# A change to a kernel

A Trainium2 kernel in raw Bass for eight cores. Each change is traced through the code before it is run; then its result is given, and at the end why.

## The inputs

From the reference program:

~~~python
D_MODEL = 2048
BATCH = 1
SEQ = 512
DEPTH = 1
D_RNN = 2048
RNN_BLOCKS = 16
RNN_BLOCK = D_RNN // RNN_BLOCKS
RNN_CONV = 4
LRU_C = 8.0
D_CONV = 2048
CONF_WIDTH = 31
MEM_LEN = 256
XA_HEADS = 4
XA_HEAD_DIM = D_MODEL // XA_HEADS
N_KEYS = 128
N_EXPERTS = N_KEYS * N_KEYS
PEER_HEADS = 8
PEER_KEY_DIM = 128
PEER_HALF = PEER_KEY_DIM // 2
PEER_TOPK = 16
PEER_HK = PEER_HEADS * PEER_TOPK
PEER_TOKEN_BLOCK = 128
DN_ALPHA = (2 * DEPTH) ** 0.25
DN_BETA = (8 * DEPTH) ** -0.25
LN_EPS = 1e-5
IN_WIDTH = 2 * D_RNN + 2 * D_CONV + 2 * D_MODEL
IN_SPLITS = (D_RNN, 2 * D_RNN, 2 * D_RNN + D_CONV, 2 * D_RNN + 2 * D_CONV, 2 * D_RNN + 2 * D_CONV + D_MODEL)
kernel_name = 'hybrid_rglru_conformer_peer_deepnorm'
~~~

The reference program's inputs, by name, type and shape, before any split over the cores:

~~~text
x: float32 [1, 512, 2048]
mem: float32 [1, 256, 2048]
w_in: float32 [1, 2048, 12288]
b_in: float32 [1, 12288]
rnn_conv_w: float32 [1, 4, 2048]
rnn_conv_b: float32 [1, 2048]
rnn_w_a: float32 [1, 16, 128, 128]
rnn_b_a: float32 [1, 2048]
rnn_w_x: float32 [1, 16, 128, 128]
rnn_b_x: float32 [1, 2048]
rnn_lambda: float32 [1, 2048]
w_rnn_out: float32 [1, 2048, 2048]
conf_dw_w: float32 [1, 31, 2048]
conf_dw_b: float32 [1, 2048]
conf_ln_g: float32 [1, 2048]
conf_ln_b: float32 [1, 2048]
w_conf_out: float32 [1, 2048, 2048]
b_conf_out: float32 [1, 2048]
w_mix_out: float32 [1, 2048, 2048]
ln1_g: float32 [1, 2048]
ln1_b: float32 [1, 2048]
xa_w_q: float32 [1, 2048, 2048]
xa_w_k: float32 [1, 2048, 2048]
xa_w_v: float32 [1, 2048, 2048]
xa_w_o: float32 [1, 2048, 2048]
ln2_g: float32 [1, 2048]
ln2_b: float32 [1, 2048]
peer_w_q: float32 [1, 2048, 1024]
peer_sub_keys: float32 [1, 2, 128, 64]
peer_u: float32 [1, 16384, 2048]
peer_v: float32 [1, 16384, 2048]
ln3_g: float32 [1, 2048]
ln3_b: float32 [1, 2048]
~~~

## The kernel

This version passes the check below. Parts that the changes do not touch are left out, as marked.

~~~python
from contextlib import ExitStack
import concourse.bass as bass
from concourse import mybir
F32 = mybir.dt.float32
F32R = mybir.dt.float32r
U32 = mybir.dt.uint32
ACT = mybir.ActivationFunctionType
ALU = mybir.AluOpType
AX_X = mybir.AxisListType.X
CORES = 8
P = 128
D = 2048
HALF = D // 2
SEQ = 512
OWN = SEQ // CORES
KC = D // P
HK = KC // 2
BANK = 512
M = 256
RNN_K, CONF_K = 4, 31
WIN = 96
HALO = WIN - OWN
HEADS, HD = 4, 512
HC = HD // P
PH, NK, TOPK, PKH = 8, 128, 16, 64
# ... lines 26 to 28 left out
GELU_C = 0.7978845608028654
GELU_A = 0.044715
COLS = {}
# ... lines 32 to 34 left out
    COLS[_name] = _n
    _n += _w
NCOLS = _n
IDENT, PAIRS, ONES, DIAG, STACK = range(5)
ROWS = ("b_cg", "b_ca", "b_grnn", "b_gconf", "b_out")
LN_ROWS = ("g1", "be1", "g2", "be2", "g3", "be3")
NLN = len(LN_ROWS)
SLOTS_ALL = 13
PARTS = PHH
QUADS = OWN // PARTS
QUAD = P // PARTS
# ... lines 46 to 53 stand in the diff
class Count:
    def __init__(self, sem, known):
        self.sem, self.known, self.values = sem, known, {}
    def mark(self, name):
        assert name not in self.values, name
        self.values[name] = len(self.values) + 1
        return 1
# ... lines 61 to 77 stand in the diff
LATER = [(n, k) for n in ("mix", "q") for k in range(KC)] + [("k", c) for c in HEAD_CHUNKS]
LATER += [(n, k) for n in ("v", "xo", "pq") for k in range(HK if n == "pq" else KC)]
def load_order():
    order = []
    for q, t in enumerate(FIRST):
        order += [("xw", q), t]
    order += [("xr", 0)]
    for c, tiles in enumerate(SLOTS):
        for i, t in enumerate(tiles):
            order.append(t)
# ... lines 88 to 90 left out
def program(nc, dram, known):
    top = ExitStack()
    counts = {}
    with top:
        def sb(name, shape, dt=F32, ctx=top):
            return ctx.enter_context(nc.sbuf_tensor(name, shape, dt))
        def sem(name):
            return top.enter_context(nc.semaphore(name))
        def count(name):
            counts[name] = Count(sem(name), known.get(name) if known else None)
            return counts[name]
        psum = top.enter_context(nc.psum_tensor("psum", [P, 8, BANK], F32))
        def pair(p):
            return psum[:, 2 * p:2 * p + 2, :].rearrange("p b n -> p (b n)")
        consts = sb("consts", [P, 5 * P])
        square = [consts[:, k * P:(k + 1) * P] for k in range(5)]
        vec = sb("vec", [P, NCOLS])
# ... lines 108 to 114 left out
        xres = sb("residual", [P, HALF])
        cwin = sb("conf_window", [P, KC * WIN])
        hown = sb("h_own", [P, HALF])
        actx = ExitStack()
        xc = sb("lru_conv", [P, SEQ], ctx=actx)
        r1 = {i: sb(f"conv{i}", [P, HALF], ctx=actx) for i in range(4)}
        xp = sb("lru_padded", [P, RNN_K - 1 + SEQ], ctx=actx)
        la, ix, av, tv, sq = (sb(f"lru_{n}", [P, SEQ], ctx=actx) for n in ("la", "ix", "a", "tanh", "root"))
        gw = sb("lru_gates", [P, 2 * GATES], ctx=actx)
        mask = sb("mask", [P, SEQ], ctx=actx)
# ... lines 125 to 160 left out
        t1, t2, gfm = tm
        sp = [cst[:, k * KC:(k + 1) * KC] for k in range(8)]
        *cst_sum, conf_mean, conf_sd = (cstat[:, k * OWN:(k + 1) * OWN] for k in range(4))
        cwq, keys = cwin[:, 0:HALF], cwin[:, HALF:HALF + 2 * NK]
        qk_tm = [t1, hown]
        cand, eq, junk = cwq, hown, [t1, t2]
# ... lines 167 to 175 stand in the diff
        def slots_of(name, k=0):
            v = vec[:, COLS[name] + k * KC:COLS[name] + (k + 1) * KC]
            return v.unsqueeze(2).to_broadcast([P, KC, OWN])
        def by_slot(v):
            return v.rearrange("p (s t) -> p s t", t=OWN)
        V, A, E, G = count("vector_done"), count("scalar_done"), count("tensor_done"), count("pool_done")
        tile_used = count("tile_used")
# ... lines 183 to 187 left out
        row_in = {n: sem(f"in_{n}") for n in ("b_cg0", "b_cg1", "b_ca0", "b_ca1") + ROWS[2:]}
# ... lines 189 to 192 left out
        before = {}
# ... lines 194 to 200 left out
        def tile(t):
            return ring[place[t]]
# ... lines 203 to 207 left out
        def load_row(eng, name, dst):
            if name[:-1] in row_names:
                src = dram["rows"][ROWS.index(name[:-1])]
                k = int(name[-1])
                for n, start, w in ((OWN, 0, BANK), (HALO, BANK, M)):
                    for b in range(P // n):
                        part = src[k * HALF + b * w:k * HALF + (b + 1) * w]
                        eng.dma_start(dst[b * n:(b + 1) * n, start:start + w], part.unsqueeze(0).to_broadcast([n, w]))\
                           .then_inc(row_in[name], 16)
                return
            src = dram["rows"][ROWS.index(name)]
            for k in range(2):
                eng.dma_start(dst[k * OWN:(k + 1) * OWN, :],
                              src[k * HALF:(k + 1) * HALF].unsqueeze(0).to_broadcast([OWN, HALF]))\
                   .then_inc(row_in[name], 16)
        with nc.Block() as block:
            @block.sync
            def _(sp):
                def load(t):
                    if t[0] == "xw":
                        sp.dma_start(x[:, t[1] * D:(t[1] + 1) * D], dram["xw"][t[1]]).then_inc(x_in[t[1]], 16)
                        return
                    if before[t] is not None:
                        sp.wait_ge(tile_used.sem, tile_used.at(before[t]))
                    n = dram[t[0]].shape[-1]
                    sp.dma_start(tile(t)[:, 0:n], dram[t[0]][t[1]]).then_inc(loaded[place[t]], 16)
                def load_gates(c):
                    i = c // GATE_PAIR
                    if i > 1:
# ... lines 237 to 243 stand in the diff
                        sp.dma_start(vec[:, :], dram["vecs"]).then_inc(vec_in, 16)
                        sp.dma_start(mask[:, :], dram["mask"].to_broadcast([P, SEQ])).then_inc(mask_in, 16)
                        sp.dma_start(consts[:, :], dram["consts"]).then_inc(const_in, 16)
                        load_gates(0)
                        load_gates(GATE_PAIR)
                    if t == ("rnn", KC - 1):
                        sp.wait_ge(tile_used.sem, tile_used.at(("xr", KC - 1)))
                        sp.dma_start(mem[:, :].rearrange("p (m n) -> p m n", m=2),
                                     dram["mem"].rearrange("(m p) n -> p m n", p=P)).then_inc(mem_in, 16)
# ... lines 253 to 260 stand in the diff
                        sp.dma_start(keys, dram["keys"]).then_inc(keys_in, 16)
                sp.wait_ge(A.sem, A.at("x2_hi"))
                sp.wait_ge(V.sem, V.at("x2_lo"))
                for part, src in enumerate((x2_hi, x2_lo)):
                    for k in range(2):
                        sp.dma_start(x_rows[part * OWN:(part + 1) * OWN, k * HALF:(k + 1) * HALF].bitcast(F32),
                                     src[k * OWN:(k + 1) * OWN, :].bitcast(F32)).then_inc(rows_moved, 16)
                for b in range(2):
                    sp.wait_ge(V.sem, V.at(f"ln3_x{b}"))
                    sp.dma_start(dram["out"][:, b * BANK:(b + 1) * BANK], xres[:, b * BANK:(b + 1) * BANK])\
                      .then_inc(out_sent, 16)
                sp.wait_ge(out_sent, 32)
            @block.gpsimd
# ... lines 274 to 293 stand in the diff
                for g in range(PARTS):
                    pool.memset(wide_e[g][:, :], 0.0).then_inc(G.sem, G.mark(f"wide_e{g}"))
                    pool.memset(wide_g[g][:, :], 0.0).then_inc(G.sem, G.mark(f"wide_g{g}"))
                pool.iota(iota_u[:, :], [[1, TOPK]], base=0, channel_multiplier=0).then_inc(G.sem, G.mark("iota"))
                for g in range(2 * OWN):
                    if g < OWN and g % QUADS == 0:
                        pool.wait_ge(V.sem, V.at(f"rows{g // QUADS}"))
                    if g < SLOTS_ALL:
                        pool.wait_ge(tile_used.sem, tile_used.at(last[g]))
                    else:
                        old = g - SLOTS_ALL
                        if old < OWN:
                            pool.wait_ge(V.sem, V.at(f"dot{old}_1"))
# ... lines 307 to 313 left out
            def _(pe):
                def square_tile(p, lhs, t, first, last, w=HALF):
# ... lines 316 to 321 left out
                    ins.then_inc(tile_used.sem, tile_used.mark(t))
                def window_tile(t):
# ... lines 324 to 335 left out
                    ins.then_inc(tile_used.sem, tile_used.mark(t))
                def transposes(name, src, p, halves_of=None):
                    for j in range(HK):
                        if halves_of and j % 4 == 0:
                            pe.wait_ge(V.sem, V.at(f"{halves_of}{j // 4}"))
                        ins = pe.transpose(psum[:, 2 * p + j // 4, (j % 4) * P:(j % 4 + 1) * P],
                                           src[:, j * P:(j + 1) * P], square[IDENT])
# ... lines 343 to 354 stand in the diff
                    pe.wait_ge(gw_in[c // GATE_PAIR % 2], 16 * (c // GATE_PAIR // 2 + 1))
                    pe.wait_ge(V.sem, V.at(f"conv{c}_{RNN_K - 1}"))
                    if c:
                        pe.wait_ge(A.sem, A.at(f"thi{c - 1}"))
                    for j in range(2):
                        start = (c % (2 * GATE_PAIR)) * 2 * P + j * P
                        ins = pe.matmul(psum[:, 2 + j, :], gw[:, start:start + P], xc[:, :], start=True, stop=True)
                    ins.then_inc(E.sem, E.mark(f"gates{c}"))
                def window_transposes(k):
                    pe.wait_ge(V.sem, V.at(f"c{k}"))
                    for to, start, matrix in ((win_own["cg"], 0, IDENT), (win_halo["cg"], BANK, DIAG)):
                        for j in range(to.shape[-1] // P):
                            ins = pe.matmul(to[:, j * P:(j + 1) * P], t2[:, start + j * P:start + (j + 1) * P],
                                            square[matrix], start=True, stop=True)
                    ins.then_inc(E.sem, E.mark(f"T_c{k}"))
                def conf_stat(i):
                    pe.wait_ge(V.sem, V.at(f"conf_sum{i}"))
                    pe.matmul(psum[:, 4 + i, 0:OWN], square[ONES], cst_sum[i], start=True, stop=True)\
                      .then_inc(E.sem, E.mark(f"conf_stat{i}"))
                def lru_out(k):
                    pe.wait_ge(V.sem, V.at("gconf"))
                    pe.wait_ge(V.sem, V.at("r_first" if k < HK else f"own{k}"))
                    square_tile(3, hown[:, at(k)], ("rnn", k), k == 0, k == KC - 1)
                for q, t in enumerate(FIRST):
                    pe.wait_ge(x_in[q], 16)
# ... lines 380 to 398 stand in the diff
                        if n in ("cg0", "ca0", "ca1"):
                            window_tile(t)
                        elif n == "cg1":
                            pe.wait_ge(A.sem, A.at("cwin0_1"))
                            window_tile(t)
                        elif n == "cfo":
                            pe.wait_ge(V.sem, V.at("conf_out"))
                            square_tile(2, r1[0][:, at(k)], t, k == 0, k == KC - 1)
                        elif n == "rnn":
                            lru_out(k)
                        else:
                            if n != "gr":
# ... lines 411 to 419 stand in the diff
                transposes("merged", t1, 2)
                pe.wait_ge(A.sem, A.at("merged_fm"))
                pe.wait_ge(V.sem, V.at("merged_fm"))
                def norm_row(n, i, p):
                    pe.wait_ge(ln_in, 32)
                    row = 2 * (n - 1) + i
                    for b in range(2):
                        ins = pe.matmul(psum[:, 2 * (p + i) + b, :], row_pick[:, row * P:(row + 1) * P],
# ... lines 428 to 436 left out
                for k in range(KC):
                    square_tile(3, t2[:, at(k)], ("mix", k), k == 0, k == KC - 1)
                    if k in (5, 7, 9, 11):
                        i = (k - 5) // 2
                        if i >= 2:
                            done = V if i % 2 else A
                            pe.wait_ge(done.sem, done.at(f"mem_t{i - 2}"))
# ... lines 444 to 588 left out
                for n in range(OWN):
# ... lines 590 to 597 left out
                    for k in range(2):
                        i = 2 * n + k
                        if i >= 3:
                            pe.wait_ge(V.sem, V.at(f"dot{(i - 3) // 2}_{(i - 3) % 2}"))
# ... lines 602 to 606 left out
                        ins.then_inc(E.sem, E.mark(f"row{n}_{k}"))
                pe.wait_ge(V.sem, V.at(f"dot{OWN - 1}_1"))
# ... lines 609 to 624 left out
            def _(act):
                def window_tanh(k):
                    act.wait_ge(V.sem, V.at(f"cg{k}"))
                    act.activation(t1[:, 0:BANK + M], t1[:, 0:BANK + M], ACT.Tanh, scale=0.5)\
                       .then_inc(A.sem, A.mark(f"th_c{k}"))
                def window_in(k):
                    act.wait_ge(E.sem, E.at(f"T_c{k}"))
                    for i, (n, src, w) in enumerate(((OWN, win_own["cg"], BANK), (HALO, win_halo["cg"], M))):
                        to = HALO if n == OWN else 0
                        win = cwin[:, :].rearrange("p (b j h t) -> p b j h t", b=P // n, h=2, t=WIN)
                        act.activation(win[:, :, :, k, to:to + n],
                                       src.rearrange("p (j b t) -> p b j t", b=P // n, t=n),
                                       ACT.Copy, scale=0.5).then_inc(A.sem, A.mark(f"cwin{k}_{i}"))
                def lru_first(c):
                    act.wait_ge(V.sem, V.at(f"xp{c}"))
                    if c:
                        act.wait_ge(V.sem, V.at(f"ix{c - 1}"))
                    act.activation(xc[:, :], xp[:, 0:SEQ], ACT.Identity, scale=col("rnn_w", c),
                                   bias=col("rnn_b", c)).then_inc(A.sem, A.mark(f"conv{c}_0"))
                def lru_second(c):
                    act.wait_ge(E.sem, E.at(f"gates{c}"))
                    if c:
                        act.wait_ge(V.sem, V.at(f"own{c - 1}"))
                    act.activation(la[:, :], psum[:, 2, :], ACT.Tanh, bias=half_b[:, c:c + 1], scale=0.5)\
                       .then_inc(A.sem, A.mark(f"thr{c}"))
                    act.activation(ix[:, :], psum[:, 3, :], ACT.Tanh, bias=half_b[:, KC + c:KC + c + 1], scale=0.5)\
                       .then_inc(A.sem, A.mark(f"thi{c}"))
                    act.wait_ge(V.sem, V.at(f"la{c}"))
                    act.activation(tv[:, :], la[:, :], ACT.Tanh, scale=decay[:, c:c + 1])\
                       .then_inc(A.sem, A.mark(f"tanh{c}"))
                    act.activation(sq[:, :], la[:, :], ACT.Exp, scale=decay[:, KC + c:KC + c + 1])\
                       .then_inc(A.sem, A.mark(f"a2{c}"))
                    act.activation(av[:, :], la[:, :], ACT.Exp, scale=decay[:, c:c + 1])\
                       .then_inc(A.sem, A.mark(f"a{c}"))
                    act.wait_ge(V.sem, V.at(f"m2{c}"))
                    act.activation(sq[:, :], sq[:, :], ACT.Sqrt, scale=-1.0).then_inc(A.sem, A.mark(f"root{c}"))
                def first_bank(name, dst, p, scale=1.0):
                    act.activation(dst[:, 0:BANK], psum[:, 2 * p, :], ACT.Copy, scale=scale)\
                       .then_inc(A.sem, A.mark(name))
                act.wait_ge(V.sem, V.at("sp_abs"))
                act.activation(sp[0], sp[1], ACT.Exp, scale=-1.0).then_inc(A.sem, A.mark("sp_exp"))
                act.wait_ge(V.sem, V.at("sp_w"))
# ... lines 667 to 708 stand in the diff
                           .then_inc(A.sem, A.mark("conf_sd"))
# ... lines 710 to 716 stand in the diff
                    act.wait_ge(V.sem, V.at(f"{name}_mean"))
                    act.activation(scratch, z, ACT.Square, bias=stat[:, 2:3], accum_out=stat[:, 1:2])\
                       .then_inc(A.sem, A.mark(f"{name}_sum1"))
# ... lines 720 to 722 left out
                for i in (0, 2):
                    act.wait_ge(E.sem, E.at(f"T_mem{i}"))
                    act.activation(mem_t[:, i * 4 * M:(i + 1) * 4 * M], pair(0), ACT.Copy)\
# ... lines 726 to 728 left out
                act.wait_ge(tile_used.sem, tile_used.at(("mix", KC - 1)))
                first_bank("x1_fm", t2, 0)
                act.wait_ge(tile_used.sem, tile_used.at(("q", KC - 1)))
# ... lines 732 to 734 left out
                def keys_out(j):
                    act.wait_ge(tile_used.sem, tile_used.at(("k", HEAD_CHUNKS[j * HC + HC - 1])))
# ... lines 737 to 752 left out
                def p_mem_in(g):
                    act.wait_ge(E.sem, E.at(f"pm{g}_0"))
                    act.activation(pm_t[:, g * D:g * D + HALF], pair(1), ACT.Copy).then_inc(A.sem, A.mark(f"pm{g}_0"))
# ... lines 756 to 768 left out
                act.wait_ge(tile_used.sem, tile_used.at(("v", HK - 1)))
# ... lines 770 to 774 left out
                act.wait_ge(tile_used.sem, tile_used.at(("xo", KC - 1)))
                first_bank("x2_fm", t2, 0)
                act.activation(x2_hi[:, :], xres[:, :], ACT.Copy).then_inc(A.sem, A.mark("x2_hi"))
# ... lines 778 to 780 left out
                act.wait_ge(tile_used.sem, tile_used.at(("pq", HK - 1)))
                act.activation(t1[:, P:BANK], psum[:, 3, P:], ACT.Copy).then_inc(A.sem, A.mark("pq_tm_others"))
# ... lines 783 to 788 left out
                for i in range(PARTS):
                    act.wait_ge(V.sem, V.at(f"arg{i}"))
                    g = slice(i * QUADS, (i + 1) * QUADS)
                    act.activation(poly[:, g], poly[:, g], ACT.Tanh, scale=GELU_C).then_inc(A.sem, A.mark(f"gelu{i}"))
                act.wait_ge(A.sem, A.at("root_table2"))
                act.activation(stat[:, 7:8], eps[:, :], ACT.Sqrt).then_inc(A.sem, A.mark("root_table3"))
                norm("ln3", 2, xres[:, :], t1[:, :])
            @block.vector
            def _(dve):
                def own(ins, name):
                    ins.then_inc(V.sem, V.mark(name))
                    dve.wait_ge(V.sem, V.at(name))
                def window_gate(k):
                    for n in ("b_cg", "b_ca"):
                        dve.wait_ge(row_in[f"{n}{k}"], 16 * (P // OWN + P // HALO))
# ... lines 804 to 810 stand in the diff
                           .then_inc(V.sem, V.mark(f"{n}{k}"))
                    dve.wait_ge(V.sem, V.at(f"ca{k}"))
                    dve.wait_ge(A.sem, A.at(f"th_c{k}"))
                    dve.scalar_tensor_tensor(t2[:, 0:BANK + M], t1[:, 0:BANK + M], 1.0, t2[:, 0:BANK + M], ALU.add, ALU.mult)\
                       .then_inc(V.sem, V.mark(f"c{k}"))
                def lru_first(c):
                    dve.wait_ge(tile_used.sem, tile_used.at(("xr", c)))
                    if c:
# ... lines 819 to 825 stand in the diff
                        if k == 1:
                            dve.wait_ge(V.sem, V.at(f"xp{c}"))
                            dve.wait_ge(A.sem, A.at(f"conv{c}_0"))
                        else:
                            dve.wait_ge(V.sem, V.at(f"conv{c}_{k - 1}"))
# ... lines 831 to 860 stand in the diff
                    if c < HK:
                        dve.tensor_copy(hown[:, at(c)], la[:, SEQ - OWN:]).then_inc(V.sem, V.mark(f"own{c}"))
                    else:
                        dve.scalar_tensor_tensor(hown[:, at(c)], la[:, SEQ - OWN:], 0.5, gfm[:, at(c)], ALU.mult, ALU.mult)\
                           .then_inc(V.sem, V.mark(f"own{c}"))
                def spread_t(v):
                    return v.unsqueeze(1).to_broadcast([P, KC, OWN])
                def second_bank(name, dst, p, scale=None):
                    if scale is None:
# ... lines 870 to 888 left out
                own(dve.tensor_tensor(lw, lw, a4, ALU.add), "sp_9")
                dve.tensor_scalar(decay[:, 0:KC], lw, -4.0, None, ALU.mult).then_inc(V.sem, V.mark("decay0"))
                dve.tensor_scalar(decay[:, KC:], lw, -8.0, None, ALU.mult).then_inc(V.sem, V.mark("decay1"))
# ... lines 892 to 954 stand in the diff
                        b = by_slot(r1[0][:, :])
# ... lines 956 to 961 stand in the diff
                dve.wait_ge(tile_used.sem, tile_used.at(("cfo", KC - 1)))
                dve.wait_ge(row_in["b_out"], 32)
                own(dve.scalar_tensor_tensor(cwq, pair(2), 0.5, cwq, ALU.mult, ALU.add), "y_conf")
# ... lines 965 to 971 stand in the diff
                dve.wait_ge(V.sem, V.at("gated_conf"))
                dve.tensor_tensor(t1[:, :], t1[:, :], cwq, ALU.add).then_inc(V.sem, V.mark("merged"))
                dve.wait_ge(E.sem, E.at("T_merged"))
                second_bank("merged_fm", t2, 2, 0.5)
                def norm(name, bank, rows_at):
# ... lines 977 to 986 left out
                    for b in range(2):
                        part = slice(b * BANK, (b + 1) * BANK)
# ... lines 989 to 993 left out
                for i in (1, 3):
                    dve.wait_ge(E.sem, E.at(f"T_mem{i}"))
                    dve.tensor_copy(mem_t[:, i * 4 * M:(i + 1) * 4 * M], pair(1)).then_inc(V.sem, V.mark(f"mem_t{i}"))
                dve.wait_ge(tile_used.sem, tile_used.at(("mix", KC - 1)))
# ... lines 998 to 1002 left out
                dve.wait_ge(tile_used.sem, tile_used.at(("q", KC - 1)))
# ... lines 1004 to 1006 left out
                def keys_out(j):
                    dve.wait_ge(tile_used.sem, tile_used.at(("k", HEAD_CHUNKS[j * HC + HC - 1])))
# ... lines 1009 to 1024 left out
                def p_mem_in(g):
                    dve.wait_ge(E.sem, E.at(f"pm{g}_1"))
                    dve.tensor_copy(pm_t[:, g * D + HALF:(g + 1) * D], pair(2)).then_inc(V.sem, V.mark(f"pm{g}_1"))
# ... lines 1028 to 1071 left out
                def pick_experts(g):
                    dve.wait_ge(E.sem, E.at(f"key_scores{g}"))
                    own16, place16 = s16[g], i16u[g]
                    first, second = (own16[:, k * TOPK:(k + 1) * TOPK] for k in range(2))
# ... lines 1076 to 1109 left out
                    part = slice(g * QUADS, (g + 1) * QUADS)
# ... lines 1111 to 1123 left out
                for t in range(OWN):
# ... lines 1125 to 1140 left out
                    if t % QUADS == QUADS - 1:
# ... lines 1142 to 1152 left out
                        for k in range(PARTS):
                            start, step = i * QUADS * OWN + k, OWN + PARTS
                            part = slice(k * QUAD, (k + 1) * QUAD)
# ... lines 1156 to 1162 left out
def kernel(**inputs):
# ... lines 1164 to 1179 left out
    def by_slot(v):
        return v.reshape(-1, 2, HK, P).transpose(3, 0, 2, 1).reshape(P, -1)
    w_xr, w_gr, w_ca, w_cg, w_grnn, w_gconf = (a["w_in"][0][:, i * D:(i + 1) * D] for i in range(6))
    b_xr, b_gr, b_ca, b_cg, b_grnn, b_gconf = (a["b_in"][0][i * D:(i + 1) * D] for i in range(6))
# ... lines 1184 to 1212 left out
    for n in range(CORES):
        window = x[n * OWN:n * OWN + SEQ]
# ... lines 1215 to 1222 left out
        own = window[-OWN:].reshape(OWN, 2, HALF).transpose(1, 0, 2).reshape(P, HALF)
# ... lines 1224 to 1226 left out
    def build(known):
        nc = bacc.Bacc("TRN2", target_bir_lowering=False, num_devices=CORES)
        dram = {n: nc.dram_tensor(f"d_{n}", v.shape, F32, kind="ExternalInput").ap() for n, v in maps[0].items()}
        dram["out"] = nc.dram_tensor("out", (P, HALF), F32, kind="ExternalOutput").ap()
        return nc, program(nc, dram, known)
    _, known = build(None)
    nc, _ = build(known)
# ... lines 1234 to 1236 left out
~~~

## The check

Each version is built for the chip and then run in the instruction-level simulator with its race detector on. The run must end, and the outputs must be finite and agree with the reference within bounds. A version can fail by a data race, a semaphore race, a deadlock, NaN or inf, wrong values, a read of memory that it has not written, or a refusal by the build. The simulator fills memory that was never written with NaN and refuses most reads of bytes that still belong to an earlier tile.

## Change 1, to the kernel above

~~~diff
--- before.py
+++ after.py
@@ -46,8 +46,8 @@
 GATE_PAIR = 2
 GATES = GATE_PAIR * 2 * P
 EARLY_DOTS = 8
-POOL_TAPS = 18
-TAP_SLOTS = {7: range(0, 4), 8: range(4, 7), 9: range(7, 10), 10: range(10, CONF_K - POOL_TAPS)}
+TAPS = [(h, k) for h in range(2) for k in range(CONF_K)]
+TAP_SLOTS = dict(zip(range(3, 11), (8, 8, 6, 9, 6, 8, 8, 9)))
 def at(c):
     start = (c % HK) * P + (c // HK) * OWN
     return slice(start, start + OWN)
@@ -61,17 +61,13 @@
     def at(self, name):
         return self.known[name] if self.known else 1
 def mixer_order():
-    window = [(n, k) for n in ("cg0", "ca0", "cg1", "ca1") for k in range(HK)]
-    others = [(n, k) for n in ("gr", "grnn", "gconf", "cfo", "rnn") for k in range(KC)]
-    early, cfo = 10, others.index(("cfo", 0))
-    others = others[:cfo] + others[cfo + KC:cfo + KC + early] + others[cfo:cfo + KC] + others[cfo + KC + early:]
-    first, window = window[:4], window[4:]
-    slots = []
-    for n_window, n_other in zip([4, 4, 4] + [4] * 4 + [0] * 9, [2, 2, 3, 3, 3, 3, 3, 6, 7, 6, 5, 5, 7, 7, 7, 6]):
-        tiles = [others[:n_other], window[:n_window]]
-        slots.append(tiles[1] + tiles[0] if len(slots) == 6 else tiles[0] + tiles[1])
-        others, window = others[n_other:], window[n_window:]
-    return first, slots, others
+    names = ("cg0", "ca0"), ("cg1", "ca1"), ("gr", "grnn", "gconf", "rnn", "cfo")
+    window0, window1, squares = ([(n, k) for n in part for k in range(KC if part is names[2] else HK)] for part in names)
+    gr, grnn, gconf, rnn, cfo = (squares[i * KC:(i + 1) * KC] for i in range(5))
+    early, late = rnn[:KC - 4], rnn[KC - 4:]
+    slots = [window0[4:10], window0[10:], gr[:4] + window1[:3], window1[3:10], window1[10:] + gr[4:5], gr[5:12], gr[12:],
+             grnn[:7], grnn[7:], gconf[:HK], gconf[HK:], early[:6], early[6:11], early[11:] + cfo[:4], cfo[4:10], cfo[10:]]
+    return window0[:4], slots, late
 FIRST, SLOTS, REST = mixer_order()
 HEAD_ORDER = (0, 2, 1, 3)
 HEAD_CHUNKS = [hd * HC + k for hd in HEAD_ORDER for k in range(HC)]
@@ -167,9 +163,7 @@
         pq_fm = gfm
         win_own = {"cg": psum[:, 4, :], "ca": psum[:, 5, :]}
         win_halo = {"cg": psum[:, 1, 0:M], "ca": psum[:, 1, M:2 * M]}
-        SECOND_BANK = 9
-        def xr_bank(c):
-            return psum[:, c % 2 if c >= SECOND_BANK else 0, :]
+        xr_bank = psum[:, 0, :]
         KEY_BANKS = (0, 1, 6, 0)
         def col(name, k=0):
             return vec[:, COLS[name] + k:COLS[name] + k + 1]
@@ -237,7 +231,7 @@
                         sp.wait_ge(E.sem, E.at(f"gates{c - GATE_PAIR - 1}"))
                     sp.dma_start(gw[:, (i % 2) * GATES:(i % 2 + 1) * GATES], dram["gates_w"][i]).then_inc(gw_in[i % 2], 16)
                 for t in order_a:
-                    if t[0] == "xr" and t[1] % GATE_PAIR == 1 and t[1] > GATE_PAIR:
+                    if t[0] == "xr" and t[1] % GATE_PAIR == 1 and t[1] > GATE_PAIR + 1:
                         load_gates(t[1] - 1)
                     load(t)
                     if t == ("xr", 0):
@@ -253,8 +247,8 @@
                         sp.dma_start(ln_rows[:, :], dram["ln_rows"]).then_inc(ln_in, 16)
                         sp.dma_start(row_pick[:, :], dram["ln_row_pick"]).then_inc(ln_in, 16)
                     if t == ("ca0", 0):
-                        load_row(sp, "b_cg0", r1[0])
-                        load_row(sp, "b_ca0", r1[1])
+                        load_row(sp, "b_cg0", r1[2])
+                        load_row(sp, "b_ca0", r1[3])
                 for t in order_b:
                     load(t)
                     if t == ("pq", 0):
@@ -274,20 +268,6 @@
             def _(pool):
                 pool.memset(eps[:, :], EPS).then_inc(G.sem, G.mark("eps"))
                 pool.memset(xp[:, 0:RNN_K - 1], 0.0).then_inc(G.sem, G.mark("pad"))
-                pool.wait_ge(A.sem, A.at("cwin1_1"))
-                pool.wait_ge(V.sem, V.at("c1"))
-                win = cwin[:, :].rearrange("p (s t) -> p s t", t=WIN)
-                for k in range(CONF_K - POOL_TAPS, CONF_K):
-                    first = k == CONF_K - POOL_TAPS
-                    dst = r1[2] if first else r1[3]
-                    if not first:
-                        pool.wait_ge(G.sem, G.at(f"add{k - 1}"))
-                    pool.tensor_tensor(by_slot(dst[:, :]), win[:, :, k + 2:k + 2 + OWN], slots_of("conf_w", k), ALU.mult)\
-                        .then_inc(G.sem, G.mark(f"add{k}" if first else f"tap{k}"))
-                    if not first:
-                        pool.wait_ge(G.sem, G.at(f"tap{k}"))
-                        pool.tensor_tensor(r1[2][:, :], r1[2][:, :], r1[3][:, :], ALU.add)\
-                            .then_inc(G.sem, G.mark(f"add{k}"))
                 pool.wait_ge(V.sem, V.at("o_tm"))
                 pool.wait_ge(A.sem, A.at("o_tm"))
                 pool.memset(spread[:, :], 0.0).then_inc(G.sem, G.mark("spread"))
@@ -343,12 +323,10 @@
                     ins.then_inc(E.sem, E.mark(f"T_{name}"))
                 def xr(c):
                     in_ring(pe, ("xr", c))
-                    if c == SECOND_BANK:
-                        pe.wait_ge(A.sem, A.at("cwin1_1"))
-                    elif c:
-                        pe.wait_ge(V.sem, V.at(f"xp{c - 1 if c < SECOND_BANK else c - 2}"))
+                    if c:
+                        pe.wait_ge(V.sem, V.at(f"xp{c - 1}"))
                     for k in range(KC):
-                        ins = pe.matmul(xr_bank(c), tile(("xr", c))[:, k * P:(k + 1) * P], x[:, k * SEQ:(k + 1) * SEQ],
+                        ins = pe.matmul(xr_bank, tile(("xr", c))[:, k * P:(k + 1) * P], x[:, k * SEQ:(k + 1) * SEQ],
                                         start=k == 0, stop=k == KC - 1)
                     ins.then_inc(tile_used.sem, tile_used.mark(("xr", c)))
                 def lru_gates(c):
@@ -380,19 +358,20 @@
                     window_tile(t)
                 for c in range(KC):
                     xr(c)
-                    if c:
-                        lru_gates(c - 1)
-                    if c == 3:
+                    if c == 2:
                         pe.wait_ge(const_in, 16)
                         window_transposes(0)
-                    if c == 6:
+                    if c == 5:
+                        window_transposes(1)
+                    if c == 7:
                         pe.wait_ge(A.sem, A.at("gr_tm"))
                         pe.wait_ge(V.sem, V.at("gr_tm"))
                         transposes("gr", xres, 3)
-                    if c == 7:
-                        window_transposes(1)
+                    if c == 12:
+                        conf_stat(1)
                     for i, t in enumerate(SLOTS[c]):
-                        if i == len(SLOTS[c]) // 2:
+                        if i == (len(SLOTS[c]) + 1) // 2:
+                            lru_gates(c)
                             if c == 11:
                                 conf_stat(0)
                         n, k = t
@@ -411,9 +390,6 @@
                                 taken = "gr_bias" if n == "grnn" else "grnn"
                                 pe.wait_ge(V.sem, V.at(taken))
                             square_tile(3, xown(k), t, k == 0, k == KC - 1)
-                    if c == 12:
-                        conf_stat(1)
-                lru_gates(KC - 1)
                 for t in REST:
                     lru_out(t[1])
                 pe.wait_ge(V.sem, V.at("merged"))
@@ -667,42 +643,35 @@
                 act.activation(sp[3], sp[2], ACT.Ln).then_inc(A.sem, A.mark("sp_ln"))
                 act.wait_ge(vec_in, 16)
                 for c in range(KC):
-                    if c == 3:
-                        window_tanh(0)
+                    if c in (2, 5):
+                        window_tanh(c // 5)
                     if c == 7:
-                        window_tanh(1)
-                    if c == 6:
                         act.wait_ge(tile_used.sem, tile_used.at(("gr", KC - 1)))
                         first_bank("gr_tm", xres, 3)
+                    if c == 8:
+                        act.wait_ge(V.sem, V.at("gelu"))
+                        load_row(act, "b_grnn", xres)
+                    if c == 11:
+                        act.wait_ge(V.sem, V.at(f"conv_add1_{CONF_K - 1}"))
+                        load_row(act, "b_out", cwq)
+                    lru_first(c)
+                    if c in (2, 5):
+                        window_in(c // 5)
+                    if c == 2:
+                        act.wait_ge(V.sem, V.at("ca0"))
+                        load_row(act, "b_cg1", r1[2])
+                        load_row(act, "b_ca1", r1[3])
+                    if c == 7:
+                        act.wait_ge(V.sem, V.at("gr_arg"))
+                        act.activation(xres[:, :], xres[:, :], ACT.Tanh, scale=GELU_C).then_inc(A.sem, A.mark("gr_tanh"))
                     if c == 9:
                         act.wait_ge(V.sem, V.at("grnn"))
+                        load_row(act, "b_gconf", xres)
                         act.activation(t1[:, :], t1[:, :], ACT.Tanh, scale=0.5).then_inc(A.sem, A.mark("th_rnn"))
-                        load_row(act, "b_gconf", xres)
-                    if c == 12:
+                    if c == 11:
                         act.wait_ge(V.sem, V.at("gconf"))
                         act.dma_start(xres[:, :], dram["x_own"]).then_inc(res_in, 16)
                         act.activation(t2[:, :], t2[:, :], ACT.Tanh, scale=0.5).then_inc(A.sem, A.mark("th_conf"))
-                    if c == 12:
-                        act.wait_ge(V.sem, V.at("conf_center"))
-                        act.activation(r1[1][:, :], r1[0][:, :], ACT.Square).then_inc(A.sem, A.mark("conf_sq"))
-                    if c in (3, 7):
-                        window_in(c // 7)
-                    if c == 8:
-                        act.wait_ge(V.sem, V.at("gelu"))
-                        load_row(act, "b_grnn", xres)
-                    if c == 3:
-                        act.wait_ge(V.sem, V.at("c0"))
-                        load_row(act, "b_cg1", r1[0])
-                        load_row(act, "b_ca1", r1[1])
-                    if c:
-                        lru_second(c - 1)
-                    lru_first(c)
-                    if c == 10:
-                        act.wait_ge(V.sem, V.at("join"))
-                        load_row(act, "b_out", cwq)
-                    if c == 6:
-                        act.wait_ge(V.sem, V.at("gr_arg"))
-                        act.activation(xres[:, :], xres[:, :], ACT.Tanh, scale=GELU_C).then_inc(A.sem, A.mark("gr_tanh"))
                     if c == 12:
                         act.wait_ge(E.sem, E.at("conf_stat1"))
                         act.activation(conf_sd, psum[:, 5, 0:OWN], ACT.Sqrt, bias=eps[:, :])\
@@ -710,7 +679,10 @@
                         act.wait_ge(V.sem, V.at("conf_affine"))
                         act.activation(r1[1][:, :], r1[0][:, :], ACT.Tanh, scale=0.5)\
                            .then_inc(A.sem, A.mark("conf_tanh"))
-                lru_second(KC - 1)
+                    lru_second(c)
+                    if c == 11:
+                        act.wait_ge(V.sem, V.at("conf_center"))
+                        act.activation(r1[1][:, :], r1[0][:, :], ACT.Square).then_inc(A.sem, A.mark("conf_sq"))
                 act.wait_ge(E.sem, E.at("T_merged"))
                 first_bank("merged_fm", t2, 2, scale=0.5)
                 def norm(name, bank, z, scratch):
@@ -804,7 +776,7 @@
                     if k:
                         dve.wait_ge(E.sem, E.at("T_c0"))
                     dve.wait_ge(tile_used.sem, tile_used.at((f"ca{k}", HK - 1)))
-                    for n, to, row in (("cg", t1, r1[0]), ("ca", t2, r1[1])):
+                    for n, to, row in (("cg", t1, r1[2]), ("ca", t2, r1[3])):
                         dve.tensor_tensor(to[:, 0:BANK], win_own[n], row[:, 0:BANK], ALU.add)\
                            .then_inc(V.sem, V.mark(f"{n}{k}_own"))
                         dve.tensor_tensor(to[:, BANK:BANK + M], win_halo[n], row[:, BANK:BANK + M], ALU.add)\
@@ -819,7 +791,7 @@
                         dve.wait_ge(V.sem, V.at(f"conv{c - 1}_3"))
                     else:
                         dve.wait_ge(G.sem, G.at("pad"))
-                    dve.scalar_tensor_tensor(xp[:, RNN_K - 1:], xr_bank(c), col("b_xr", c), mask[:, :],
+                    dve.scalar_tensor_tensor(xp[:, RNN_K - 1:], xr_bank, col("b_xr", c), mask[:, :],
                                              ALU.add, ALU.mult).then_inc(V.sem, V.mark(f"xp{c}"))
                 def lru_conv(c):
                     for k in range(1, RNN_K):
@@ -831,30 +803,33 @@
                         dve.scalar_tensor_tensor(xc[:, :], xp[:, k:k + SEQ], col("rnn_w", k * KC + c), xc[:, :],
                                                  ALU.mult, ALU.add).then_inc(V.sem, V.mark(f"conv{c}_{k}"))
                 win = cwin[:, :].rearrange("p (s t) -> p s t", t=WIN)
-                def tap_product(k):
-                    dst = r1[0] if k == 0 else r1[1]
-                    own(dve.tensor_tensor(by_slot(dst[:, :]), win[:, :, k + 2:k + 2 + OWN], slots_of("conf_w", k), ALU.mult),
-                        f"tap{k}")
-                def tap_sum(k):
+                def by_half(v, h):
+                    return v.rearrange("p (j h t) -> p j h t", h=2, t=OWN)[:, :, h, :]
+                def weights_of(name, h, k=0):
+                    v = vec[:, COLS[name] + k * KC:COLS[name] + (k + 1) * KC]
+                    return v.rearrange("p (j h) -> p j h", h=2)[:, :, h].unsqueeze(2).to_broadcast([P, HK, OWN])
+                def tap(h, k):
                     if k == 0:
-                        own(dve.tensor_tensor(by_slot(r1[0][:, :]), by_slot(r1[0][:, :]), slots_of("conf_b"), ALU.add),
-                            "conv_add0")
-                    else:
-                        own(dve.tensor_tensor(r1[0][:, :], r1[0][:, :], r1[1][:, :], ALU.add), f"conv_add{k}")
-                def lru_second(c, tap=None):
+                        dve.wait_ge(A.sem, A.at(f"cwin{h}_1"))
+                    src = win[:, :, k + 2:k + 2 + OWN].rearrange("p (j h) t -> p j h t", h=2)[:, :, h, :]
+                    acc, product = by_half(r1[0][:, :], h), by_half((r1[1] if k else r1[0])[:, :], h)
+                    own(dve.tensor_tensor(product, src, weights_of("conf_w", h, k), ALU.mult), f"tap{h}_{k}")
+                    own(dve.tensor_tensor(acc, acc, product if k else weights_of("conf_b", h), ALU.add),
+                        f"conv_add{h}_{k}")
+                def lru_second(c, taps):
                     dve.wait_ge(A.sem, A.at(f"thr{c}"))
                     dve.scalar_tensor_tensor(la[:, :], la[:, :], 1.0, mask[:, :], ALU.add, ALU.mult)\
                        .then_inc(V.sem, V.mark(f"la{c}"))
                     dve.wait_ge(A.sem, A.at(f"thi{c}"))
                     dve.scalar_tensor_tensor(ix[:, :], ix[:, :], 1.0, xc[:, :], ALU.add, ALU.mult)\
                        .then_inc(V.sem, V.mark(f"ix{c}"))
-                    if tap is not None:
-                        tap_product(tap)
+                    for t in taps[:1]:
+                        tap(*t)
                     dve.wait_ge(A.sem, A.at(f"a2{c}"))
                     dve.scalar_tensor_tensor(sq[:, :], sq[:, :], 1.0, tv[:, :], ALU.add, ALU.mult)\
                        .then_inc(V.sem, V.mark(f"m2{c}"))
-                    if tap is not None:
-                        tap_sum(tap)
+                    for t in taps[1:]:
+                        tap(*t)
                     dve.wait_ge(A.sem, A.at(f"root{c}"))
                     own(dve.scalar_tensor_tensor(ix[:, :], ix[:, :], 0.5, sq[:, :], ALU.mult, ALU.mult), f"u{c}")
                     own(dve.tensor_tensor_scan(la[:, :], av[:, :], ix[:, :], 0.0, ALU.mult, ALU.add), f"h{c}")
@@ -892,63 +867,37 @@
                 dve.tensor_scalar(half_b[:, :], vec[:, COLS["b_a"]:COLS["b_a"] + 2 * KC], 0.5, None, ALU.mult)\
                    .then_inc(V.sem, V.mark("half_b"))
                 dve.wait_ge(mask_in, 16)
+                taps = list(TAPS)
                 for c in range(KC):
-                    if c == 3:
-                        window_gate(0)
+                    mine, taps = taps[:TAP_SLOTS.get(c, 0)], taps[TAP_SLOTS.get(c, 0):]
+                    if c in (2, 5):
+                        window_gate(c // 5)
                     if c == 7:
-                        window_gate(1)
-                    if c == 6:
                         dve.wait_ge(tile_used.sem, tile_used.at(("gr", KC - 1)))
                         second_bank("gr_tm", xres, 3)
-                    if c == 12:
-                        dve.wait_ge(tile_used.sem, tile_used.at(("gconf", KC - 1)))
-                        dve.wait_ge(row_in["b_gconf"], 32)
-                        dve.tensor_tensor(t2[:, :], pair(3), xres[:, :], ALU.add).then_inc(V.sem, V.mark("gconf"))
-                    if c == 6:
-                        dve.wait_ge(E.sem, E.at("T_gr"))
-                        own(dve.tensor_tensor(by_slot(gfm[:, :]), by_slot(pair(3)), slots_of("b_gr"), ALU.add), "gr_bias")
-                    if c == 12:
-                        dve.wait_ge(E.sem, E.at("conf_stat0"))
-                        own(dve.tensor_copy(conf_mean, psum[:, 4, 0:OWN]), "conf_mean")
-                        dve.tensor_tensor(by_slot(r1[0][:, :]), by_slot(r1[0][:, :]), spread_t(conf_mean), ALU.subtract)\
-                           .then_inc(V.sem, V.mark("conf_center"))
-                        dve.wait_ge(A.sem, A.at("conf_sq"))
-                        dve.tensor_reduce(cst_sum[1], r1[1][:, :].rearrange("p (s t) -> p t s", t=OWN), AX_X, ALU.add)\
-                           .then_inc(V.sem, V.mark("conf_sum1"))
-                    if c == 8:
-                        dve.wait_ge(A.sem, A.at("gr_tanh"))
-                        own(dve.scalar_tensor_tensor(gfm[:, :], xres[:, :], 1.0, gfm[:, :], ALU.add, ALU.mult), "gelu")
                     if c == 9:
-                        done, gelu = (v[:, :].rearrange("p (j h t) -> p j h t", h=2, t=OWN)[:, :, 0, :]
-                                      for v in (hown, gfm))
-                        dve.wait_ge(V.sem, V.at(f"own{HK - 1}"))
-                        dve.scalar_tensor_tensor(done, done, 0.5, gelu, ALU.mult, ALU.mult)\
-                           .then_inc(V.sem, V.mark("r_first"))
-                    if c == 7:
-                        dve.wait_ge(A.sem, A.at("cwin0_1"))
-                        dve.wait_ge(A.sem, A.at("cwin1_1"))
-                    if c:
-                        lru_second(c - 1, TAP_SLOTS[c][0] if c in TAP_SLOTS else None)
-                    lru_first(c)
-                    lru_conv(c)
-                    if c == 6:
-                        own(dve.tensor_tensor(xres[:, :], gfm[:, :], gfm[:, :], ALU.mult), "gr_sq")
-                        own(dve.tensor_scalar(xres[:, :], xres[:, :], GELU_A, 1.0, ALU.mult, ALU.add), "gr_poly")
-                        dve.tensor_tensor(xres[:, :], xres[:, :], gfm[:, :], ALU.mult).then_inc(V.sem, V.mark("gr_arg"))
-                    if c == 8:
                         dve.wait_ge(tile_used.sem, tile_used.at(("grnn", KC - 1)))
                         dve.wait_ge(row_in["b_grnn"], 32)
                         dve.wait_ge(E.sem, E.at("T_c1"))
                         dve.tensor_tensor(t1[:, :], pair(3), xres[:, :], ALU.add).then_inc(V.sem, V.mark("grnn"))
-                    if c in TAP_SLOTS:
-                        for k in TAP_SLOTS[c][1:]:
-                            tap_product(k)
-                            tap_sum(k)
-                    if c == 10:
-                        dve.wait_ge(G.sem, G.at(f"add{CONF_K - 1}"))
-                        own(dve.tensor_tensor(r1[0][:, :], r1[0][:, :], r1[2][:, :], ALU.add), "join")
+                    if c == 11:
+                        dve.wait_ge(tile_used.sem, tile_used.at(("gconf", KC - 1)))
+                        dve.wait_ge(row_in["b_gconf"], 32)
+                        dve.tensor_tensor(t2[:, :], pair(3), xres[:, :], ALU.add).then_inc(V.sem, V.mark("gconf"))
                         dve.tensor_reduce(cst_sum[0], r1[0][:, :].rearrange("p (s t) -> p t s", t=OWN), AX_X, ALU.add)\
                            .then_inc(V.sem, V.mark("conf_sum0"))
+                    if c == 12:
+                        dve.wait_ge(A.sem, A.at("conf_sq"))
+                        dve.tensor_reduce(cst_sum[1], r1[1][:, :].rearrange("p (s t) -> p t s", t=OWN), AX_X, ALU.add)\
+                           .then_inc(V.sem, V.mark("conf_sum1"))
+                    lru_first(c)
+                    lru_conv(c)
+                    if c == 7:
+                        dve.wait_ge(E.sem, E.at("T_gr"))
+                        own(dve.tensor_tensor(by_slot(gfm[:, :]), by_slot(pair(3)), slots_of("b_gr"), ALU.add), "gr_bias")
+                        own(dve.tensor_tensor(xres[:, :], gfm[:, :], gfm[:, :], ALU.mult), "gr_sq")
+                        own(dve.tensor_scalar(xres[:, :], xres[:, :], GELU_A, 1.0, ALU.mult, ALU.add), "gr_poly")
+                        dve.tensor_tensor(xres[:, :], xres[:, :], gfm[:, :], ALU.mult).then_inc(V.sem, V.mark("gr_arg"))
                     if c == 12:
                         dve.wait_ge(A.sem, A.at("conf_sd"))
                         own(dve.reciprocal(conf_sd, conf_sd), "conf_rstd")
@@ -956,6 +905,23 @@
                         own(dve.tensor_tensor(b, b, spread_t(conf_sd), ALU.mult), "conf_scaled")
                         own(dve.tensor_tensor(b, b, slots_of("conf_g"), ALU.mult), "conf_gain")
                         dve.tensor_tensor(b, b, slots_of("conf_be"), ALU.add).then_inc(V.sem, V.mark("conf_affine"))
+                    for t in mine[:-3]:
+                        tap(*t)
+                    lru_second(c, mine[-3:])
+                    if c == 7:
+                        dve.wait_ge(A.sem, A.at("gr_tanh"))
+                        own(dve.scalar_tensor_tensor(gfm[:, :], xres[:, :], 1.0, gfm[:, :], ALU.add, ALU.mult), "gelu")
+                        done, gelu = (v[:, :].rearrange("p (j h t) -> p j h t", h=2, t=OWN)[:, :, 0, :]
+                                      for v in (hown, gfm))
+                        dve.wait_ge(V.sem, V.at(f"own{HK - 1}"))
+                        dve.scalar_tensor_tensor(done, done, 0.5, gelu, ALU.mult, ALU.mult)\
+                           .then_inc(V.sem, V.mark("r_first"))
+                    if c == 11:
+                        dve.wait_ge(E.sem, E.at("conf_stat0"))
+                        own(dve.tensor_copy(conf_mean, psum[:, 4, 0:OWN]), "conf_mean")
+                        dve.tensor_tensor(by_slot(r1[0][:, :]), by_slot(r1[0][:, :]), spread_t(conf_mean), ALU.subtract)\
+                           .then_inc(V.sem, V.mark("conf_center"))
+                    if c == 12:
                         dve.wait_ge(A.sem, A.at("conf_tanh"))
                         dve.scalar_tensor_tensor(r1[0][:, :], r1[1][:, :], 1.0, r1[0][:, :], ALU.add, ALU.mult)\
                            .then_inc(V.sem, V.mark("conf_out"))
@@ -965,7 +931,6 @@
                 dve.wait_ge(A.sem, A.at("th_conf"))
                 dve.scalar_tensor_tensor(cwq, t2[:, :], 1.0, cwq, ALU.add, ALU.mult)\
                    .then_inc(V.sem, V.mark("gated_conf"))
-                lru_second(KC - 1)
                 dve.wait_ge(tile_used.sem, tile_used.at(("rnn", KC - 1)))
                 dve.wait_ge(A.sem, A.at("th_rnn"))
                 own(dve.scalar_tensor_tensor(t1[:, :], t1[:, :], 1.0, pair(3), ALU.add, ALU.mult), "gated_rnn")
~~~

### Trace

1. Hunks in order.
- Constants: `POOL_TAPS` goes; `TAPS` holds 62 pairs (h, k); `TAP_SLOTS` covers c=3..10.
- `mixer_order`: new tile order.
- `xr_bank`: always bank 0.
- Gate loads: start at `t[1] > GATE_PAIR + 1`.
- Row loads: `b_cg0`, `b_ca0` go to `r1[2]`, `r1[3]`.
- Pool: the tap loop goes.
- PE: `xr` waits on `xp{c-1}`; `lru_gates(c)` moves inside slot c; window transposes at c=2 and 5, gr transposes at 7, `conf_stat(1)` before slot 12.
- ACT: `lru_second(c)` follows `lru_first(c)`; window, row, gr, gelu and conformer steps are moved.
- DVE: per-half taps; the same reordering; the trailing `lru_second(KC - 1)` goes.

2. Tile order. `window0` is cg0 0-7, ca0 0-7. FIRST is cg0 0-3; slot 0 is cg0 4-7, ca0 0-1; slot 1 is ca0 2-7; slot 2 is gr 0-3, cg1 0-2; slot 3 is cg1 3-7, ca1 0-1; slot 4 is ca1 2-7, gr 4; slots 5 and 6 finish gr; 7 and 8 are grnn (7+9); 9 and 10 gconf; 11 and 12 rnn 0-10; 13 rnn 11, cfo 0-3; 14 and 15 cfo 4-15; REST rnn 12-15. Every tile occurs once, in ascending k, so first and last flags fit.

3. Tap count: 8+8+6+9+6+8+8+9 = 62. The first four (c=3..6) give 31, all h=0. h=1 starts at c=7 and ends at c=10. For an empty `mine`, both slices are empty. No tap is lost.

4. Tap addressing. `window_in(k)` writes `"p (b j h t)"` at h=k; slot s is `(b j)*2 + h`. The tap takes `"p (j h) t -> p j h t"` at the same h. Accumulator, product and weights are each [P, 8, 64]. For k=0 the product goes into `r1[0]` and `conf_b` is added; for k>0 it goes into `r1[1]`. Each result is followed by a wait through `own`. The last column read is 30+2+64 = 96 = WIN. All operands are SBUF, legal on VectorE.

5. Can the taps read `cwin` before it is written? h=0 waits `cwin0_1`, from ACT at c=2; h=1 waits `cwin1_1`, from c=5. ACT completes in strict FIFO order, so `_1` covers `_0`. ACT's `window_in(1)` may overlap the c=5 taps of h=0. Its writes are 96-column slots of h=1, the reads are slots of h=0: the ranges interleave but no byte is shared. Only a detector that used bounding ranges would object.

6. Start of the windows, c=2. DVE `window_gate(0)` waits ca0 7 (slot 1) and the rows in `r1[2]`, `r1[3]`. ACT runs `window_tanh(0)` before `lru_first(2)`, so `th_c0` arrives. PE runs xr(2), needing `xp1`, then transposes on `c0`. ACT conv2_0 waits `xp2`, which follows `c0` on DVE. Slot 2 has 7 tiles; gates2 comes at i=4, after gr 0-3, with `conv2_3` available. Then cg1 waits `cwin0_1`, which precedes ACT's wait for gates2. No cycle.

7. The new row load waits `ca0` instead of `c0`. `ca0` is the last mark that reads the rows; `c0` reads only t1 and t2. VectorE's queue is strict FIFO, so the earlier reads are covered. The taps no longer share these buffers.

8. c=5: ca1 7 is in slot 4. DVE makes `c1` with ACT's `th_c1`; PE transposes after xr(5); ACT takes `T_c1` after conv5_0. Bank 1 holds cg and ca halves: does the transposes' `start=True` spoil an open group there? Transposes 0 precede cg1 and transposes 1 follow ca1 7, so none is open.

9. Gate weights. After loads 0 and 2, xr5 triggers `load_gates(4)`, xr7 6. PE at c=4 waits `gw_in[0]` at 16*(4//2//2+1) = 32: the second load. At c=6 it waits 32 on `gw_in[1]`: again the second. The old bound `> 2` appears to load pair 2 a second time at xr3, making that sum 32 too early; the new bound removes the duplicate. Load 4 waits gates1, after which pair 0 is free. At c=14, load 14 waits gates11.

10. Moving gates(c) before xr(c+1) makes PE need a load queued just before xr(c+1). Lines 88 to 90, which place xr, are left out. With xr(c+1) within slot c, at most a few tiles stand between the gate point and that load, while reuse looks back over a ring indicated as 13 tiles by `SLOTS_ALL`. The printed part shows no cycle.

11. LRU buffers and banks. xr(c) overwrites bank 0 after `xp{c-1}`. gates(c) overwrites banks 2 and 3 after `thi{c-1}`. ACT's new xc waits `ix{c-1}`; PE's read ended before `thr{c-1}`. New la, ix, a and root values wait `own{c-1}`. The scan waits `root{c}`, which follows ACT's reads of la. At c=15 the loop itself now produces own15 before REST needs it.

12. c=7. Both engines copy gr (slot 6). PE transposes into pair 3; DVE makes `gr_bias` after conv7; only then do grnn 0-3 and gates7 at i=4 run. ACT waits `gr_arg` before `lru_second(7)`, and DVE issues `gr_arg` before waiting `thr7`. Then come own7, gelu and `r_first`. ACT waits gelu at c=8 before replacing xres. own8 reads finished gfm.

13. c=9 to 11. `grnn` waits grnn 15 (slot 8), its row and `T_c1`; gconf then reuses pair 3. ACT loads `b_gconf` after `grnn`. At c=11 `gconf` waits gconf 15 (slot 10). `b_out` overwrites the window after `conv_add1_30`, the final tap. That tap on DVE needs only `a2` of c=10 from ACT, issued before ACT's c=11 wait.

14. Conformer. `conf_sum0` precedes DVE `lru_first(11)`; PE does gates11 and `conf_stat0` at i=3 of slot 11. DVE centers after lru_second(11); ACT squares after its own. At c=12 DVE sums before `xp12`; PE does `conf_stat1` after xr(12); ACT makes `conf_sd` after conv12_0; DVE normalizes after conv12; ACT's tanh precedes `thr12`. DVE `lru_second(12)` gets gates12 after rnn 6-8, needing at most own8. `conf_out` follows, and cfo 0 waits on it. Bank 5's ACT read is ordered through that chain. No deadlock.

15. Removed Pool waits: no printed line still names `join`, `add30` or SECOND_BANK. Pool's later memsets wait `o_tm`, unchanged. At rnn 15 the sync load waits xr 15, and all gconf uses of x precede it on PE. rnn 12-15 wait own12-15; `gated_rnn` waits rnn 15. cfo uses pair 2 and rnn pair 3, so the split rnn group stays intact.

16. Weighing. No fault was established. The riskiest new access is the tap read of `cwin` beside `window_in(1)`; it closes with `dve.wait_ge(A.sem, A.at(f"cwin{h}_1"))` for its own half and with disjoint slots for the other. Remaining doubt is a race report on interleaved ranges and the unseen load placement. The forecast is a pass.

Verdict before the run: it passes the check (chance of passing: 80 in 100).

### Result

The version passed the check. It also gave the right result on a Trainium2 chip.

## Why change 1 passed

A near version read memory that it had not written, or went out of bounds:

~~~text
RuntimeError: Attempt to read data for sbuf tensor conv0 (id: 33) accessed memory that's uninitialized
~~~

From that version to this one:

~~~diff
--- before.py
+++ after.py
@@ -906,7 +906,7 @@
                         own(dve.tensor_tensor(b, b, slots_of("conf_g"), ALU.mult), "conf_gain")
                         dve.tensor_tensor(b, b, slots_of("conf_be"), ALU.add).then_inc(V.sem, V.mark("conf_affine"))
-                    for t in mine[3:]:
+                    for t in mine[:-3]:
                         tap(*t)
-                    lru_second(c, mine[:3])
+                    lru_second(c, mine[-3:])
                     if c == 7:
                         dve.wait_ge(A.sem, A.at("gr_tanh"))
~~~

Each half's sum lives in `r1[0]`, and only the k=0 tap starts it: `(r1[1] if k else r1[0])` sends the first product there, and every later tap adds to it. The same tap alone executes `dve.wait_ge(A.sem, A.at(f"cwin{h}_1"))`. So k=0 must run first in its half. `for t in mine[:-3]` followed by `lru_second(c, mine[-3:])` keeps list order: at c=3, taps 0 to 4 run, then 5, 6 and 7. At c=7 the six taps of h=1 run as 0 to 2, then 3 to 5.

The near version ran `mine[3:]` first, so c=3 began with tap (0, 3). Its product went to `r1[1]`; its add then read `r1[0]`, named `conv0`. Nothing had written it, since the row loads now go to `r1[2]` and `r1[3]`. That is the tensor of the message; the message does not name the instruction, so tap (0, 3)'s add is the likely reader. That order also runs taps 3 to 7 before the explicit `cwin0_1` wait, which does no harm here: DVE has already waited for `thr2` at c=2, and ACT marks `thr2` after `cwin0_1` on the same counter. Tap 0 would later overwrite their sums (not run). The deciding rule, that an accumulator is written before it is read, comes from the code; the checker's refusal of unwritten bytes is in the message.

The trace in hindsight. The forecast was right. Steps 3 and 4 came nearest: 62 taps, 31 per half, with k=0 writing `r1[0]`. Neither ran the two slices in execution order, which is where the near version broke; step 16 named the `cwin` read as the riskiest access instead. Step 10 rested on left-out load placement and a guessed ring of 13 tiles. The result settles its doubt about a deadlock and step 5's doubt about a report on interleaved ranges. Step 9's remark about a repeated load concerns the older version, which this result does not test.

To carry over. When a change splits a list of accumulation steps across two places, write out the executed order for the first group of each accumulator, and check that the step which initializes it and holds its explicit input wait runs first.
